# A change to a kernel

A Trainium2 kernel in raw Bass. Each change is traced through the code before it is run; then its result is given, and at the end why.

## The inputs

From the reference program:

~~~python
D_MODEL = 1024
BATCH = 1
SEQ = 256
DEPTH = 2
D_MIX = D_MODEL
D_FF = 2816
NSA_HEADS = 8
NSA_KV_GROUPS = 2
NSA_HEAD_DIM = 64
NSA_GROUP_SIZE = NSA_HEADS // NSA_KV_GROUPS
NSA_OUT = NSA_HEADS * NSA_HEAD_DIM
NSA_KV_DIM = NSA_KV_GROUPS * NSA_HEAD_DIM
CMP_BLOCK = 32
CMP_STRIDE = 16
SLC_BLOCK = 64
SLC_TOPK = 8
WINDOW = 512
Q_BLOCK = 128
POOL_WINDOWS = (2, 4, 8, 16)
POOL_GROUPS = 4
POOL_GROUP_DIM = 64
POOL_DIM = POOL_GROUPS * POOL_GROUP_DIM
GLA_HEADS = 4
GLA_KEY_DIM = 32
GLA_VAL_DIM = 64
GLA_GATE_RANK = 16
GLA_TAU = 16.0
GLA_CHUNK = 64
GLA_QK = GLA_HEADS * GLA_KEY_DIM
GLA_OUT = GLA_HEADS * GLA_VAL_DIM
IN_SPLITS = (NSA_OUT, NSA_KV_DIM, NSA_KV_DIM, NSA_KV_DIM, NSA_KV_DIM, NSA_KV_DIM, NSA_KV_DIM,
             3 * NSA_HEADS, POOL_DIM, GLA_QK, GLA_QK, GLA_OUT, GLA_GATE_RANK, GLA_OUT)
D_IN = NSA_OUT + 6 * NSA_KV_DIM + 3 * NSA_HEADS + POOL_DIM + 2 * GLA_QK + 2 * GLA_OUT + GLA_GATE_RANK
ALPHA = (2.0 * DEPTH) ** 0.25
LN_EPS = 1e-5
def setup_inputs(seed=0):
    out = dict(first_inputs(seed))
    for name, value in second_inputs(seed + 1).items():
        if name != "x":
            out[name + "_2"] = value
    return out
def setup_inputs(seed=0):
    import zlib
    import numpy as np
    out = dict(_drawn_inputs(seed))
    spreads = {}
    factors = {'cmp_pe': 3.684,
     'gla_ba': 3.363,
     'gla_norm_g': 3.501,
     'ada_b_2': 2.834,
     'ln_mix_b_2': 3.331,
     'ln_ffn_g_2': 8.388,
     'ln_ffn_b_2': 9.415,
     'mlstm_conv_b_2': 4.379,
     'mlstm_norm_w_2': 35.122,
     'mlstm_skip_2': 42.294,
     's5_lambda_re_2': 64.0,
     's5_lambda_im_2': 54.36,
     's5_b_re_2': 47.824,
     's5_b_im_2': 63.448,
     's5_c_re_2': 63.232,
     's5_c_im_2': 49.792,
     's5_log_dt_2': 40.752,
     's5_b_glu_2': 23.86,
     'ln_mix_g_2': 3.007}
    for name, (base, spread) in spreads.items():
        noise = np.random.default_rng([zlib.crc32(name.encode()), seed]).standard_normal(out[name].shape)
        drawn = base * np.exp(spread * noise) if base else spread * noise
        out[name] = __import__('jax').numpy.asarray(drawn.astype(out[name].dtype))
    for name, factor in factors.items():
        out[name] = (out[name] * factor).astype(out[name].dtype)
    return out
~~~

## The kernel

This version passes the check below. Parts that the changes do not touch are left out, as marked.

~~~python
from contextlib import ExitStack
import numpy as np
import concourse.bass as bass
from concourse import mybir
F32 = mybir.dt.float32
F32R = mybir.dt.float32r
U32 = mybir.dt.uint32
ALU = mybir.AluOpType
ACT = mybir.ActivationFunctionType
AX_X = mybir.AxisListType.X
P = 128
SEQ = 256
NT = SEQ // P
D = 1024
KD = D // P
DEPTH = 2
D_FF = 2816
CHUNK = 512
CHUNKS = [(c, min(CHUNK, D_FF - c)) for c in range(0, D_FF, CHUNK)]
NC = len(CHUNKS)
NG = NC * NT
# ... lines 22 to 34 left out
D_IN = sum(n for _, n in IN_SIZES)
# ... lines 36 to 48 left out
def shape_constants():
# ... lines 50 to 53 left out
    parts["ident"] = (p == f)
    parts["ones"] = np.ones((P, P))
# ... lines 56 to 90 left out
        self.sem, self.value = sem, 0
# ... lines 92 to 98 left out
        self.sem, self.names = sem, list(names)
# ... lines 100 to 106 left out
    def after(self, name, rep=0):
# ... lines 108 to 110 left out
        self.slot, self.landed, self.over, self.before = slot, landed, over, before
class Ring:
# ... lines 113 to 123 left out
        before, self.over[slot] = self.over[slot], [over, over]
        return Panel(slot, self.landed[slot][0], over, [b for i, b in enumerate(before) if b is not None and b not in before[:i]])
    def take_place(self, place, over):
        slot, at = divmod(place, 2)
        self.landed[slot][at] += 16
        before, self.over[slot][at] = self.over[slot][at], over
# ... lines 130 to 132 left out
        self.place, self.landed, self.before = place, landed, before
TAIL = SLOTS
UP_HALVES = 4 * NC - 2
MOD_LATE = {UP_HALVES - 1: NC - 2, UP_HALVES + 3: NC - 1}
# ... lines 137 to 140 left out
GATE_END = {(4 * c + 1 if c < NC - 1 else UP_HALVES - 2): c for c in range(NC)}
UP_END = {(4 * c + 3 if c < NC - 1 else UP_HALVES - 1): c for c in range(NC)}
# ... lines 143 to 146 left out
def build_program(nc, A, out, const_at, upto=None):
# ... lines 148 to 150 left out
def program(nc, A, out, const_at, stages, ctx):
    def sb(name, shape, dt=F32):
        return ctx.enter_context(nc.sbuf_tensor(name, shape, dt))
    def sem(name):
        return ctx.enter_context(nc.semaphore(name))
    psum = ctx.enter_context(nc.psum_tensor("psum", [P, 8, 512], F32))
    n_const = sum(n for _, n in const_at.values())
    consts = sb("consts", [P, n_const])
    def const(name):
        start, n = const_at[name]
        return consts[:, start:start + n]
    ident, ones = const("ident"), const("ones")
    x = sb("x", [P, NT, D])
    lnp = sb("lnp", [P, 3, D])
    bn = sb("bn", [P, NT, 2, 6])
    mv = sb("mv", [P, NT, 2])
    std = sb("std", [P, NT])
    rstd = sb("rstd", [P, NT])
    table_of = sb("table_of", [P, 1])
    eps = sb("eps", [P, 5])
    cols_a = sb("cols_a", [P, 120])
    cols_b = sb("cols_b", [P, 110])
    lam = sb("lam", [P, 96])
    pe_col = sb("pe_col", [P, DEPTH * 2, CMP_BLOCK])
    cond = sb("cond", [P, KD])
    w2bd = sb("w2bd", [P, DEPTH * 2, P])
    poolbd = sb("poolbd", [P, DEPTH * 2, P])
    gla_wa2 = sb("gla_wa2", [16, DEPTH, P])
    gla_norm = sb("gla_norm", [P, DEPTH, GLA_H * GLA_V])
# ... lines 180 to 189 stand in the diff
    y_dram = nc.dram_tensor("y_rows", [(EXPERTS - 1) * P, D], F32, kind="Internal").ap()
    rows_clear = sb("rows_clear", [P, 1])
    row_of_token = sb("row_of_token", [P, 2, NT], U32)
    ARENA = 18480
    places = (("ring", [P, SLOTS, SLOT]), ("tail", [P, HALF]), ("xT", [P, KD, SEQ]), ("z", [P, NT, D]), ("arena", [P, ARENA]))
    with ExitStack() as named:
        ring, tail, xT, z, arena = (named.enter_context(nc.sbuf_tensor(n, shape, F32)) for n, shape in places)
    ring_r, tail_r, xT_r, z_r, arena_r = (sb(n + "_r", shape, F32R) for n, shape in places)
# ... lines 198 to 211 left out
    cols_b_nat = cv.take(P)
    lam_nat = cv.take(P, parts=96)
    dt_nat = cv.take(2, parts=96)
    pe_nat = cv.take(DEPTH * 2, 2, HD, parts=CMP_BLOCK)
    ring_landed = [sem(f"ring_landed{i}") for i in range(SLOTS + 1)]
# ... lines 217 to 223 stand in the diff
    param_ready = sem("param_ready")
    dve_step, act_step, pool_step = sem("dve_step"), sem("act_step"), sem("pool_step")
    lnp_landed = sem("lnp_landed")
    first_tile_done = sem("first_tile_done")
    columns_done, x_columns = sem("columns_done"), sem("x_columns")
# ... lines 229 to 231 left out
    var_ready, std_ready = sem("var_ready"), sem("std_ready")
    x_ready = sem("x_ready")
    x_turned, xT_ready = sem("x_turned"), sem("xT_ready")
    upper_ready, lower_ready, halves_used = sem("upper_ready"), sem("lower_ready"), sem("halves_used")
    xh_ready, xl_ready = sem("xh_ready"), sem("xl_ready")
# ... lines 237 to 244 stand in the diff
    chosen, ranked, over_ready = sem("chosen"), sem("ranked"), sem("over_ready")
    x_stored, indexed, index_ready, rows_landed = sem("x_stored"), sem("indexed"), sem("index_ready"), sem("rows_landed")
    pick_ready, gathered, xg_ready = sem("pick_ready"), sem("gathered"), sem("xg_ready")
    xu_ready, xgh_ready = sem("xu_ready"), sem("xgh_ready")
    spread_ready, spread_turned, spread_copied = sem("spread_ready"), sem("spread_turned"), sem("spread_copied")
# ... lines 250 to 295 left out
    def s5_pe_order():
        names = []
        for n in range(S5_UNITS + 1):
            k, odd = divmod(n, 2)
# ... lines 300 to 323 left out
    def s5_dve_order():
        names = ["k_zero"]
        for n in range(S5_UNITS):
            k, odd = divmod(n, 2)
# ... lines 328 to 336 left out
    s5A = Events(sem("s5_act"), ["dt", "mag", "abs", "cos", "mag2", "phase0", "abs0", "rot0"] + [f"bt{i}" for i in range(4)] + s5_act_order() +
                 ["ones", "bias", "up0", "up1", "up2", "gelu1", "xh1", "up3", "sig00", "sig01"] +
# ... lines 339 to 390 left out
    def landed_half(pn, e=None):
        slot, at = divmod(pn.place, 2)
        n = pn.landed if e is None else e * STRIDE["landed"][slot][at] + pn.landed
        return (ring_landed, half_landed)[at][slot], n
    def place(pn, of=None):
        slot, at = divmod(pn.place, 2)
# ... lines 397 to 402 left out
        for dst, src in pieces:
            sp.dma_start(dst, src).then_inc(ring_landed[pn.slot], 16)
    def load_half(sp, pn, src, e=None):
# ... lines 406 to 412 left out
    cols_b_at = dict(ada_b=0, c=96, pool_scale=104, gla_ba=108)
# ... lines 414 to 416 left out
    def start_sp(sp):
        sp.dma_start(ident, A["consts"][:, 0:P]).then_inc(consts_landed, 16)
        sp.dma_start(x[:, :, :], A["x"].rearrange("b (t p) d -> p (b t) d", p=P)).then_inc(x_landed, 16)
    def start_act(act):
        def load(dst, src):
            load_param(act, params_landed, NPARAM, dst, src)
        load(cols_b_nat[0:96, :], A["ada_b_2"].rearrange("l (r p) -> (l r) p", p=P))
        load(cols_b_nat[96:104, :], A["c_2"].rearrange("b (r p) -> (b r) p", p=P))
        load(cols_b_nat[104:108, :], A["pool_scale"].rearrange("l (r p) -> (l r) p", p=P))
        load(cols_b_nat[108:110, :], A["gla_ba"])
        load(cols_a_nat[0:64, :], A["mlstm_conv_w_2"].rearrange("l k (r p) -> (l k r) p", p=P))
        load(cols_a_nat[64:80, :], A["mlstm_conv_b_2"].rearrange("l (r p) -> (l r) p", p=P))
        load(cols_a_nat[80:96, :], A["mlstm_norm_w_2"].rearrange("l (r p) -> (l r) p", p=P))
        load(cols_a_nat[96:112, :], A["mlstm_skip_2"].rearrange("l (r p) -> (l r) p", p=P))
        load(cols_a_nat[112:120, :], A["s5_d_2"].rearrange("l (r p) -> (l r) p", p=P))
        load(lam_nat[0:32, :], A["s5_lambda_re_2"].rearrange("l (s g) p -> (l s) (g p)", g=2))
        load(lam_nat[32:64, :], A["s5_lambda_im_2"].rearrange("l (s g) p -> (l s) (g p)", g=2))
    def columns_sp(sp):
        def load(dst, src):
            load_param(sp, params_landed, NPARAM, dst, src)
        load(dt_nat[64:96, :], A["s5_log_dt_2"].rearrange("l (s g) -> (l s) g", g=2))
        for i in range(2):
            load(pe_nat[:, :, i, :], A["cmp_pe"].rearrange("l v j d -> j (l v) d"))
    def mix_params_sp(sp):
# ... lines 441 to 451 stand in the diff
            load(poolbd[half, :, half], A["pool_w"].rearrange("l (t h) i o -> h i (l t) o", h=2)[i])
        load(gla_wa2[:, :, :], A["gla_wa2"].rearrange("l r n -> r l n"))
        for l in range(DEPTH):
            load(gla_norm[:, l, :], A["gla_norm_g"][l].partition_broadcast(P))
    def second_params_sp(sp):
        def load(dst, src):
            load_param(sp, second_params_landed, NSECOND, dst, src)
        for i, name in enumerate(("mlstm_wq_2", "mlstm_wk_2", "mlstm_wv_2")):
            load(qkv_w[:, i, :, :], A[name][0].rearrange("(t n) i o -> (n i) t o", n=P // QKV_BLOCK))
        load(gate_w[:, :, :], rows(A["mlstm_w_gates_2"][0]))
        load(gate_b[:, :], A["mlstm_b_gates_2"][0].partition_broadcast(P))
        load(router[:, :, :], rows(A["moe_router_2"][0]))
    def columns_act(act):
        act.wait_ge(param_cols, 4)
        act.copy(cols_a[:, :], psum[:, 0, 0:120]).then_inc(param_ready, 1)
        act.copy(cols_b[:, :], psum[:, 1, 0:110]).then_inc(param_ready, 1)
        act.copy(lam[:, :], psum[:, 2, 0:96]).then_inc(param_ready, 1)
        act.copy(pe_col[:, :, :], psum[:, 3, 0:4 * CMP_BLOCK].rearrange("p (v j) -> p v j", v=4)).then_inc(param_ready, 1)
        act.wait_ge(param_ready, 4)
        act.activation(cond[:, :], cols_b[:, 96:104], ACT.Silu).then_inc(param_ready, 1)
# ... lines 472 to 481 stand in the diff
        dve.memset(eps[:, 4:5], ROUND)
        dve.memset(eps[:, 2:3], RMS_EPS).then_inc(param_rows, 1)
    def columns_dve(dve):
        dve.wait_ge(params_landed, NPARAM[0])
        dve.tensor_copy(lam_nat[64:96, :].rearrange("s (g p) -> s g p", g=2),
                        dt_nat[64:96, :].unsqueeze(2).to_broadcast([32, 2, S5_P])).then_inc(param_rows, 1)
    def start_pe(pe):
        pe.wait_ge(consts_landed, 16)
        for _ in range(8):
            pe.matmul(psum[:, 4, 0:P], ident, ident, start=True, stop=True)
# ... lines 492 to 494 left out
    def columns_pe(pe):
        pe.wait_ge(params_landed, NPARAM[0])
        pe.wait_ge(param_rows, 2)
        pe.transpose(psum[:, 0, 0:120], cols_a_nat[0:120, :], ident[0:120, 0:120]).then_inc(param_cols, 1)
        pe.transpose(psum[:, 1, 0:110], cols_b_nat[0:110, :], ident[0:110, 0:110]).then_inc(param_cols, 1)
        pe.transpose(psum[:, 2, 0:96], lam_nat[:, :], ident[0:96, 0:96]).then_inc(param_cols, 1)
        for v in range(4):
            last = pe.transpose(psum[:, 3, v * CMP_BLOCK:(v + 1) * CMP_BLOCK],
                                pe_nat[:, v, :, :].rearrange("j a d -> j (a d)"), ident[0:CMP_BLOCK, 0:CMP_BLOCK])
        last.then_inc(param_cols, 1)
    def turn_x(pe, q, t):
# ... lines 506 to 508 left out
        for b in range(2):
# ... lines 510 to 513 left out
            for k in range(4):
                last = pe.transpose(psum[:, 2 * t + b, k * P:(k + 1) * P],
                                    x[:, t, (4 * b + k) * P:(4 * b + k + 1) * P], ident)
# ... lines 517 to 524 left out
    def modulate(eng, q, i):
        l, w = divmod(q - 6, 2)
        t, b = divmod(i, 2)
        eng.wait_ge(x_turned, 4 * q + i + 1)
        for k in range(4):
            dst, src = xT[:, 4 * b + k, t * P:(t + 1) * P], psum[:, i, k * P:(k + 1) * P]
            scale, shift = (mod_col[:, l, 3 * w + v, 4 * b + k:4 * b + k + 1] for v in (1, 0))
            if eng is nc.scalar:
                last = eng.activation(dst, src, ACT.Identity, scale=scale, bias=shift)
            else:
# ... lines 535 to 541 stand in the diff
        modulate(nc.vector, q, 3)
    def split_xT_dve(dve, q, t):
        for b in range(2):
            i = 2 * t + b
            part = slice(4 * b, 4 * b + 4), slice(t * P, (t + 1) * P)
            dve.wait_ge(xT_ready, 4 * q + i + 1)
# ... lines 548 to 553 left out
        part = slice(t * P, (t + 1) * P)
        dve.wait_ge(xh_ready, NT * n + t + 1)
        dve.tensor_tensor(xT_r[:, :, part], xT[:, :, part], xh[:, t, :, :], ALU.subtract).then_inc(xl_ready, 2)
    def keep_busy(pe, at, times):
        for _ in range(times):
            pe.matmul(psum[:, at, :], ones, const("bands")[:, 0:512], start=True, stop=True)
    def wait_xT(pe, q):
        pe.wait_ge(xT_ready, 4 * q + 4)
    def ln_pool(pool, m):
# ... lines 563 to 571 left out
        pool.dma_start(lnp[:, 0, :], g.partition_broadcast(P)).then_inc(lnp_landed, 16)
        pool.dma_start(lnp[:, 1, :], b.partition_broadcast(P)).then_inc(lnp_landed, 16)
        if m >= 6:
            pool.wait_ge(gate_stored, 16 * 8)
            pool.dma_start(lnp[:, 2, :], gate_dram[m - 6].partition_broadcast(P)).then_inc(lnp_landed, 16)
    def lnp_count(m):
        return 16 * (2 * (m + 1) + max(0, m - 5))
    def ln_dve(dve, step, m, source, ready, between=None, measured=None, own=None):
# ... lines 580 to 583 left out
        def residual(t):
# ... lines 585 to 588 left out
            if m >= 6:
                dve.tensor_tensor(z[:, t, :], y, lnp[:, 2, :], ALU.mult).then_inc(*step.one())
# ... lines 591 to 601 left out
        def center(t):
            dve.scalar_tensor_tensor(z[:, t, :], z[:, t, :], mv[:, t, 0:1], lnp[:, 0, :], ALU.subtract,
                                     ALU.mult).then_inc(*step.one())
        def scale(t):
# ... lines 606 to 609 left out
            dve.scalar_tensor_tensor(x[:, t, :], z[:, t, :], rstd[:, t:t + 1], lnp[:, 1, :], ALU.mult,
                                     ALU.add).then_inc(x_ready, 1)
        def measured_half(t, i):
            cols = slice(i * CHUNK, (i + 1) * CHUNK)
            y = source(t)[:, cols]
            if m >= 6:
                dve.tensor_tensor(z[:, t, cols], y, lnp[:, 2, cols], ALU.mult).then_inc(*step.one())
# ... lines 617 to 622 left out
        def scale_halves(t):
# ... lines 624 to 627 left out
            for i, signal in enumerate((x_columns, x_ready)):
                cols = slice(i * CHUNK, (i + 1) * CHUNK)
                dve.scalar_tensor_tensor(x[:, t, cols], z[:, t, cols], rstd[:, t:t + 1], lnp[:, 1, cols], ALU.mult,
# ... lines 631 to 658 left out
    def ln_act(act, m, t):
        half = m in (0, 2, 3, 5)
        if m == 0 and t == 0:
            act.wait_ge(param_rows, 1)
        act.wait_ge(var_ready, NT * m + t + 1)
        act.activation(std[:, t:t + 1], mv[:, t, 1:2], ACT.Sqrt,
                       bias=eps[:, 0:1] if half else eps[:, 1:2]).then_inc(std_ready, 1)
# ... lines 666 to 676 left out
    ada_acc = cv.take(CHUNK)
    ada_w = cv.take(2, KD, CHUNK // 2)
    ada_w_end = cv.at
    cv = Carve(ada_w_end - 2 * HALF)
    y_sum = cv.take(NT, D)
    y_end = cv.at
    late_gate = cv.take(NT, EXPERTS + 1)
# ... lines 684 to 690 stand in the diff
    hT_slots, hTl_slots = cv.take(FT, P), cv.take(FT, P)
    xg = cv.take(KD, P)
    xu = Carve(cv.at).take(KD, P)
    xgl = cv.take(KD, P)
    cv = Carve(cv.at)
# ... lines 696 to 704 left out
    class Pass:
        def __init__(self, key, tiles=NT, e=None):
# ... lines 707 to 711 left out
            self.first = key * NG if e is None else e * (NC * tiles) + 5 * NG
# ... lines 713 to 721 left out
        def banks(self, c, t):
            b = 2 * self.tiles * ((c + 1) % 2) + 2 * t
            return psum[:, b, :], psum[:, b + 1, :]
        def groups(self, c):
            return self.first + self.tiles * (c + 1)
        def before(self, g, lag=2):
            v = self.first + (g - lag + 1)
            return v if not isinstance(v, int) or v > 0 else None
    def half_of(i):
        if i < UP_HALVES:
            c, j = divmod(i, 4)
            return ("g", c, j) if j < (2 if c < NC - 1 else 1) else ("u", c, j - (2 if c < NC - 1 else 1))
        return "d", 2 * (i - UP_HALVES), 0
    def ffn_sp(sp, key, wg, wu, wd, e=None):
        for i in range(FFN_HALVES):
# ... lines 737 to 739 left out
            else:
                c0, w = CHUNKS[c]
                k = slice(j * KD // 2, (j + 1) * KD // 2) if c < NC - 1 else slice(0, KD)
# ... lines 743 to 745 left out
                columns_sp(sp)
            if (key, i) == (0, 5):
                mix_params_sp(sp)
            if (key, i) == (1, 5):
                second_params_sp(sp)
# ... lines 751 to 757 stand in the diff
            lhs, lhs_low = parts
            pe.matmul(dst, lhs_low, rhs, start=start, stop=False)
            pe.matmul(dst, lhs, rhs, start=False, stop=False)
            return pe.matmul(dst, lhs, rhs_low, start=False, stop=stop)
        def two(dst, parts, rhs, start):
# ... lines 763 to 765 left out
        def half_up(i):
# ... lines 767 to 769 left out
            k0, nk = (4 * j, 4) if c < NC - 1 else (0, KD)
# ... lines 771 to 774 left out
            if tiles == 1 and i < 2:
                dst = r.banks(c, 0)[0][:, 0:w]
# ... lines 777 to 787 left out
            for t in range(tiles):
                dst = r.banks(c, t)[0 if is_gate else 1][:, 0:w]
# ... lines 790 to 792 left out
            for t in range(tiles):
                dst = r.banks(c, t)[0 if is_gate else 1][:, 0:w]
# ... lines 795 to 797 left out
        def opening():
# ... lines 799 to 804 left out
            def products(i, t, x_part, w_parts, start=False, stop=False):
                dst = r.banks(0, t)[i // 2][:, 0:w]
# ... lines 807 to 913 left out
        def turn(c):
            for t in range(tiles):
                g = tiles * c + t
                pe.wait_ge(h_ready, r.first + (g + 1))
                for f in range(CHUNKS[c][1] // P):
# ... lines 919 to 938 stand in the diff
                c = i // 4
                if tiles == NT and e is not None and c == 0:
                    pe.wait_ge(moe_added, e + 1)
                if c >= 2:
# ... lines 943 to 948 stand in the diff
            if r.n == 0 and i == 0:
                pe.wait_ge(xl_ready, 4)
            if i == 4 and r.n == 0:
                pe.wait_ge(param_ready, 4)
            if r.n is not None and r.n > 0 and i < 3:
                if i == 0:
                    opening()
            elif r.n is not None and i >= FFN_HALVES - UPPERS:
                if i == FFN_HALVES - 1:
                    last_halves()
            else:
                (half_up if i < UP_HALVES else half_down)(i)
# ... lines 961 to 966 stand in the diff
                mod(MOD_LATE[i])
            if i == 2 and r.n == 0:
                columns_pe(pe)
            if i == 4 * 2 + 3 and tiles == 1 and r.last:
                turn_spread(pe)
            if i == 4 * 3 + 1 and tiles == 1 and not r.last:
                index_pe(pe, e + 1)
# ... lines 974 to 977 left out
        if has_mod:
            pe.wait_ge(mod_ready, (r.n + 1) * NC)
    def upper_act(act, r, i):
        act.wait_ge(*landed_half(PN[r.key, i], r.e))
        before = PN[r.key, "upper"][i // 2].before if r.e is None and i < UPPERS else []
# ... lines 983 to 998 left out
    def ffn_act(act, r):
        tiles = r.tiles
        def silu(c):
            w = CHUNKS[c][1]
            for t in range(tiles):
# ... lines 1004 to 1009 left out
                act.activation(act_g[:, g % 2, 0:w], r.banks(c, t)[0][:, 0:w], ACT.Silu).then_inc(act_ready, 1)
        def copy_h(c):
            nf = CHUNKS[c][1] // P
            for t in range(tiles):
                act.wait_ge(h_turned, r.first + (tiles * c + t + 1))
                act.copy(r.hT[:, 4 * c:4 * c + nf, t * P:(t + 1) * P],
                         r.banks(c, t)[0][:, 0:nf * P].rearrange("p (f n) -> p f n", f=nf)).then_inc(hT_ready, 1)
        for i in range(FFN_HALVES):
# ... lines 1018 to 1030 left out
            if i == UP_HALVES + 1:
                copy_h(NC - 1)
# ... lines 1033 to 1050 left out
    def ffn_dve(dve, step, r):
        tiles = r.tiles
        def hidden(c):
# ... lines 1054 to 1056 left out
            for t in range(tiles):
# ... lines 1058 to 1062 left out
                dve.tensor_tensor(h[:, g % 2, 0:w], act_g[:, g % 2, 0:w], r.banks(c, t)[1][:, 0:w], ALU.mult)\
                   .then_inc(h_ready, 1)
        def lower_h(c):
            nf = CHUNKS[c][1] // P
            for t in range(tiles):
                part = slice(4 * c, 4 * c + nf), slice(t * P, (t + 1) * P)
                dve.wait_ge(hT_ready, r.first + (tiles * c + t + 1))
                dve.tensor_tensor(r.hTl[:, part[0], part[1]],
                                  r.banks(c, t)[0][:, 0:nf * P].rearrange("p (f n) -> p f n", f=nf),
                                  r.hT[:, part[0], part[1]], ALU.subtract).then_inc(hL_ready, 1)
        has_mod = r.n is not None and r.n < 4
        for i in range(FFN_HALVES):
            if i == UP_HALVES - 1 and r.e is None:
                lower_h(NC - 2)
# ... lines 1077 to 1084 left out
            elif r.e is not None:
                with dve.If(r.e < EXPERTS - 1):
                    lower_dve(dve, r.next(), i + 2 - FFN_HALVES)
            if i - 1 in GATE_END and GATE_END[i - 1] > 0 or i == UP_HALVES + 1:
                c = GATE_END[i - 1] - 1 if i - 1 in GATE_END else NC - 1
                if i != UP_HALVES - 1 or r.e is not None:
# ... lines 1091 to 1096 stand in the diff
                if has_mod and i in MOD_LATE:
                    mod_out(dve, r.n, MOD_LATE[i], mod_sums(r, MOD_LATE[i]))
                hidden(UP_END[i])
                if has_mod:
                    ada(dve, step, r.n, UP_END[i], 0)
                    ada(dve, step, r.n, UP_END[i], 1)
# ... lines 1103 to 1120 left out
    def ada(dve, step, n, c, j):
        i = n * NC + c
        if i == 0 and j == 0:
            dve.wait_ge(param_ready, 5)
        if i > 0 and j == 0:
            dve.wait_ge(mod_done, i)
        dve.wait_ge(ada_landed[j], 16 * (i + 1))
        sums = ada_acc[:, j * (CHUNK // 2):(j + 1) * (CHUNK // 2)]
        for k in range(KD):
            src = ada_w[:, j, k, :]
            if k == 0:
                ins = dve.tensor_scalar(sums, src, cond[:, k:k + 1], None, ALU.mult)
            else:
                ins = dve.scalar_tensor_tensor(sums, src, cond[:, k:k + 1], sums, ALU.mult, ALU.add)
            if k < KD - 1:
                ins.then_inc(*step.one())
                dve.wait_ge(*step.now())
# ... lines 1138 to 1157 stand in the diff
            if i > 0:
                pool.wait_ge(ada_ready, 2 * i - 1 + j)
            c0 = a * CHUNK + j * (CHUNK // 2)
            pool.dma_start(ada_w[:, j, :, :], rows(A["ada_w_2"][l])[:, :, c0:c0 + CHUNK // 2]).then_inc(ada_landed[j], 16)
    def gate_pool(pool, n):
        for c in range(NC):
            i = n * NC + c
            if c == 0:
                load_ada(pool, i)
            if c < NC - 1:
# ... lines 1168 to 1178 stand in the diff
    vv = cv.take(2, NT, P)
    gates = cv.take(NT, 3 * HEADS)
    zc = cv.take(2, 2, SEQ)
    g1 = cv.take(2, CMP_STRIDE)
    g1rep = cv.take(HEADS, CMP_STRIDE)
# ... lines 1184 to 1264 left out
    def mix_pe(pe, l, q):
# ... lines 1266 to 1294 left out
        def turn_p(i):
            t, b, r0, nr, nk, at = unit(i)
            pe.wait_ge(*mixV.after(f"p{i}", l))
            for g in range(GROUPS):
                for j in range(nr):
                    for kt in range(t + 1):
                        from_, to = g * CHUNK + j * nk + kt * P, kt * nr * P + j * P
                        mm = pe.transpose(bank(at + g)[:, to:to + P], p_sb[:, i % 2, from_:from_ + P], ident)
# ... lines 1303 to 1353 left out
        for t in range(NT):
            mm = pe.transpose(bank(5)[:, t * P:(t + 1) * P], gl_kd[:, t * P:(t + 1) * P], ident)
# ... lines 1356 to 1367 left out
        for n, dst in enumerate((half(5, 1), half(4, 0), half(5, 0))):
# ... lines 1369 to 1401 left out
        for v in range(2):
            for j in range(CMP_BLOCK):
                late, pos = divmod(j, CMP_STRIDE)
# ... lines 1405 to 1458 left out
        for t in range(NT):
            mm = pe.transpose(bank(2)[:, t * P:(t + 1) * P], pc[:, t, :, :].rearrange("p h n -> p (h n)"), ident)
        mm.then_inc(*mixP.inc("pcT", l))
        pe.wait_ge(*mixA.after("pcT", l))
        for t in range(NT):
            for j in range(2):
                mm = pe.transpose(bank(2)[:, (2 * t + j) * P:(2 * t + j + 1) * P], oC[:, t, j * P:(j + 1) * P], ident)
# ... lines 1466 to 1479 left out
    def mix_act(act, step, l):
# ... lines 1481 to 1487 left out
        act.activation(gl_abs, gl_abs, ACT.Ln, bias=1.0).then_inc(*mixA.inc("ln1", l))
# ... lines 1489 to 1513 left out
        act.activation(ss_std[:, :, :], ss[:, :, :], ACT.Sqrt, bias=eps[:, 2:3], scale=1.0 / GLA_V)\
           .then_inc(*mixA.inc("ss_std", l))
        def exps(i):
            t, b, r0, nr, nk, at = unit(i)
            act.wait_ge(*mixV.after(f"m{i}", l))
            for g in range(GROUPS):
                for j in range(nr):
                    u = g * nr + j
                    ins = act.activation(p_sb[:, i % 2, u * nk:(u + 1) * nk], bank(at + g)[:, j * nk:(j + 1) * nk], ACT.Exp,
                                         bias=nmax[:, i, u:u + 1], accum_out=rsum[:, i, u:u + 1])
# ... lines 1524 to 1556 left out
        for i in range(2):
            ins = act.mul(xh[:, :, 4 + i, :], bank(0)[:, i * SEQ:(i + 1) * SEQ].rearrange("p (t n) -> p t n", t=NT), cols_b[:, 104 + 2 * l + i:105 + 2 * l + i])
# ... lines 1559 to 1571 left out
    def mix_dve(dve, step, l):
# ... lines 1573 to 1579 left out
        dve.tensor_scalar(gl_min, bank(0)[:, SEQ:2 * SEQ], cols_b[:, 108 + l:109 + l], None, ALU.add)\
# ... lines 1581 to 1714 left out
        for i in range(2):
            ins = dve.scalar_tensor_tensor(xT_r[:, 4 + i, :].rearrange("p (t n) -> p t n", t=NT),
                                           bank(0)[:, i * SEQ:(i + 1) * SEQ].rearrange("p (t n) -> p t n", t=NT),
                                           cols_b[:, 104 + 2 * l + i:105 + 2 * l + i], xh[:, :, 4 + i, :], ALU.mult, ALU.subtract)
# ... lines 1719 to 1734 left out
    def mix_pool(pool, step, l):
# ... lines 1736 to 1739 left out
        pool.tensor_copy(ident_r, ident)
# ... lines 1741 to 1868 left out
    def mlstm_pe(pe):
# ... lines 1870 to 1932 left out
        for j in range(8):
            t, c4 = divmod(j, 4)
# ... lines 1935 to 1952 left out
        pe.matmul(bank(7)[:, f0 + ML_HEADS:f0 + 2 * ML_HEADS], ones, logf[:, 0, :], start=True, stop=False)
# ... lines 1954 to 1957 left out
        for j in range(NP2):
# ... lines 1959 to 1962 left out
            if j == 5:
                pe.wait_ge(*mlV.after("diag"))
                for t, to in enumerate((4, 7)):
                    mm = pe.matmul(bank(to), ones, diag[:, t, :, :].rearrange("p h n -> p (h n)"), start=True, stop=True)
# ... lines 1967 to 1977 left out
        for t in range(NT):
# ... lines 1979 to 1981 left out
            for i in range(ML_HEADS * (t + 1)):
                mm = pe.transpose(ml_turned(t)[:, i * P:(i + 1) * P], sd[t][:, i * P:(i + 1) * P], ident)
# ... lines 1984 to 1994 left out
        def turn_h(t, i):
            pe.wait_ge(*(mlV.after(f"hn{t}") if i < 2 else mlV.after(f"hs{t}{i - 2}")))
            for c in range(4):
                ct = 4 * i + c
                mm = pe.transpose(bank(4 * t + i % 2)[:, c * P:(c + 1) * P], hn[:, t, ct * P:(ct + 1) * P], ident)
# ... lines 2000 to 2002 left out
        def high_out(t, i):
            pe.wait_ge(*mlA.after(f"yh{t}{i}"))
            for k in range(4):
                j, at = divmod(k, 2)
# ... lines 2007 to 2014 left out
        def low_out(t, i):
# ... lines 2016 to 2019 left out
            for k, half in order:
                j, at = divmod(k, 2)
# ... lines 2022 to 2047 left out
    def mlstm_act(act, step):
# ... lines 2049 to 2055 left out
        for j in range(NP2):
# ... lines 2057 to 2061 left out
            for i in (2 * j, 2 * j + 1):
                ins = act.activation(xc[:, i, :], xc[:, i, :], ACT.Silu, bias=col_a("conv_b", i))
# ... lines 2064 to 2071 left out
        act.activation(logf[:, :, :], logf[:, :, :], ACT.Ln, bias=1.0).then_inc(*mlA.inc("ln1"))
# ... lines 2073 to 2076 left out
        for t in range(NT):
            nk = P * (t + 1)
            act.wait_ge(*mlV.after(f"m{t}"))
            for hh in range(ML_HEADS):
                ins = act.activation(sd[t][:, hh * nk:(hh + 1) * nk], sd[t][:, hh * nk:(hh + 1) * nk], ACT.Exp,
                                     bias=ml_neg[:, t, hh:hh + 1])
# ... lines 2083 to 2093 left out
        def deviation(t):
            act.wait_ge(*mlV.after(f"mv{t}"))
            act.activation(ml_std[:, t, :], ml_v2[:, t, :], ACT.Sqrt, bias=eps[:, 1:2]).then_inc(*mlA.inc(f"hstd{t}"))
# ... lines 2097 to 2109 left out
    def mlstm_dve(dve, step):
# ... lines 2111 to 2168 left out
        def copy_v(j):
            t, c4 = divmod(j, 4)
# ... lines 2171 to 2189 left out
        for t in range(NT):
            ins = dve.tensor_tensor(diag[:, t, :, :], ident.unsqueeze(1).to_broadcast([P, ML_HEADS, P]),
# ... lines 2192 to 2222 left out
        def moments(n):
            t, hh = divmod(n, ML_HEADS)
# ... lines 2225 to 2317 left out
        for i, part in enumerate(("re", "im")):
# ... lines 2319 to 2322 left out
    def s5_discrete_act(act):
# ... lines 2324 to 2329 left out
        act.activation(l_cos, l_cos, ACT.Sin, scale=-TURN, bias=eps[:, 3:4]).then_inc(*s5A.inc("cos"))
# ... lines 2331 to 2364 left out
    def s5_scale_b_dve(dve, step, piece):
# ... lines 2366 to 2369 left out
        later, part = divmod(piece, 2)
# ... lines 2371 to 2376 left out
        ins = dve.tensor_tensor(wide[:, part, :, :, :], b_t1.unsqueeze(2).to_broadcast([P, S5_T, 2, S5_H]), own, ALU.mult)
# ... lines 2378 to 2386 left out
    def s5_unit(n):
        k, u = divmod(n, 2)
# ... lines 2389 to 2395 left out
    def s5_sp(sp):
        sp.wait_ge(halves_used, 5 * FFN_HALVES)
        for i, part in enumerate(("re", "im")):
# ... lines 2399 to 2404 left out
        for i in range(4):
            h_, value = divmod(i, 2)
# ... lines 2407 to 2432 left out
    def s5_angles(act, k):
        if k > 0:
            act.wait_ge(*s5A.after(f"rot{k - 1}"))
        for j in range(QUAD):
            turns = turn[:, QUAD * k + j:QUAD * k + j + 1]
            act.activation(phase[:, j, :], steps, ACT.Identity, scale=turns)
            ins = act.activation((whole if k > 0 else whole_first)[:, j, :], steps, ACT.Identity, scale=turns, bias=eps[:, 4:5])
# ... lines 2440 to 2444 left out
    def s5_rotations(act, k):
# ... lines 2446 to 2453 left out
        act.activation(r[:, 0, :, :], r[:, 0, :, :], ACT.Sin, scale=-TURN, bias=eps[:, 3:4]).then_inc(*s5A.inc(f"rot{k}"))
    def s5_copy_b(act, i):
        act.wait_ge(*s5P.after(f"bt{i}"))
        half, which = divmod(i, 4)
        act.copy(BT[:, which // 2, which % 2, 4 * half:4 * half + 4, :], bank(turned_b(i)).rearrange("p (k n) -> p k n", n=P))\
           .then_inc(*s5A.inc(f"bt{i}"))
    def s5_act(act, step):
# ... lines 2461 to 2498 left out
        act.copy(glu_ones, ones[0:1, :]).then_inc(*s5A.inc("ones"))
        act.wait_ge(bias_landed, 16)
        act.copy(bias_hi, z_row[0:1, :]).then_inc(*s5A.inc("bias"))
# ... lines 2502 to 2516 left out
        part = slice(k1 - KD // 2, k1)
# ... lines 2518 to 2537 left out
    def s5_dve(dve, step):
# ... lines 2539 to 2586 left out
        dve.wait_ge(*s5A.after("bias"))
# ... lines 2588 to 2595 left out
    def gated_dve(dve, step, h_, t):
# ... lines 2597 to 2602 left out
        link(dve.tensor_tensor(gate, gate, lnp[:, 2, cols], ALU.mult))
# ... lines 2604 to 2618 left out
    def turn_b(pe, i):
        half, which = divmod(i, 4)
        for k in range(4):
            s0 = QUAD * (4 * half + k)
            mm = pe.transpose(bank(turned_b(i))[:, k * P:(k + 1) * P],
                              (b_wide, b_next)[which // 2][:, which % 2, s0:s0 + QUAD, :, :].rearrange("p s g h -> p (s g h)"),
                              ident)
# ... lines 2626 to 2629 left out
    def s5_pe(pe):
# ... lines 2631 to 2652 left out
        def turn_c(k):
# ... lines 2654 to 2658 left out
            for i in range(2):
                mm = pe.transpose(bank(7)[:, i * P:(i + 1) * P], c_nat[:, i, k, :], ident)
# ... lines 2661 to 2671 left out
        def inputs(n):
            k, u = divmod(n, 2)
# ... lines 2674 to 2687 left out
        for n in range(S5_UNITS + 1):
            k, odd = divmod(n, 2)
# ... lines 2690 to 2708 left out
        def biased(p, t):
            h_, is_value = divmod(p, 2)
# ... lines 2711 to 2753 left out
    def route_pe(pe, q):
# ... lines 2755 to 2767 left out
        pe.matmul(bank(6)[:, EXPERTS:2 * EXPERTS], ones, r_sel[:, 0, :], start=True, stop=False)
        pe.matmul(bank(6)[:, EXPERTS:2 * EXPERTS], const("upto"), r_sel[:, 1, :], start=False, stop=True)
        for t in range(NT):
            mm = pe.matmul(bank(6)[:, 2 * EXPERTS:3 * EXPERTS], ones, r_sel[:, t, :], start=t == 0, stop=t == NT - 1)
# ... lines 2772 to 2856 left out
    def turn_rows(pe, e):
        pe.wait_ge(rows_landed, 16 * e)
        for k in range(KD):
            mm = pe.transpose(bank(6 + k // 4)[:, (k % 4) * P:(k % 4 + 1) * P], x_rows[:, k * P:(k + 1) * P], ident)
# ... lines 2861 to 2870 left out
    def gathered_dve(dve, e, parts=(0, 1), ready=None):
        dve.wait_ge(*((gathered, e + 1) if ready is None else ready))
        for part in parts:
            for k in range(4 * part, 4 * part + 4):
                ins = dve.tensor_scalar(xu[:, k, :], bank(6 + k // 4)[:, (k % 4) * P:(k % 4 + 1) * P],
                                        mod_col[:, 1, 4, k:k + 1], mod_col[:, 1, 3, k:k + 1], ALU.mult, ALU.add)
            ins.then_inc(xu_ready, 1)
    def gathered_act(act, e, parts=(0, 1)):
        for part in parts:
# ... lines 2880 to 2882 left out
        for part in parts:
# ... lines 2884 to 2886 left out
    def turn_spread(pe):
        pe.wait_ge(spread_ready, 1)
        pe.wait_ge(xg_ready, 2 * EXPERTS)
        for t in range(NT):
            mm = pe.transpose(bank(6)[:, t * P:(t + 1) * P], spread[:, t, :], ident)
# ... lines 2892 to 2903 left out
        for i, dst in enumerate((z, y_sum)):
# ... lines 2905 to 2911 left out
    def summed_dve(dve, piece):
        t, which = divmod(piece, 3)
# ... lines 2914 to 2916 left out
        elif which == 1:
            dve.wait_ge(sums_ready, 3 * t + 1)
            ins = dve.tensor_tensor(z[:, t, :], z[:, t, :], lnp[:, 2, :], ALU.mult)
# ... lines 2920 to 2960 left out
    def last_dve(dve, step):
# ... lines 2962 to 2974 left out
        def center(t):
            dve.wait_ge(var_ready, NT * 9 + t + 1)
            dve.scalar_tensor_tensor(z[:, t, :], z[:, t, :], mv[:, t, 0:1], lnp[:, 0, :], ALU.subtract, ALU.mult)\
               .then_inc(*step.one())
        def scale(t):
            dve.wait_ge(std_ready, NT * 9 + t + 1)
            link(dve.reciprocal(rstd[:, t:t + 1], std[:, t:t + 1]))
            dve.scalar_tensor_tensor(x[:, t, :], z[:, t, :], rstd[:, t:t + 1], lnp[:, 1, :], ALU.mult, ALU.add)\
               .then_inc(x_ready, 1)
        for half in range(2):
            cols = slice(half * 512, (half + 1) * 512)
            dve.wait_ge(*((half_done, EXPERTS) if half == 0 else (halves_used, (5 + EXPERTS) * FFN_HALVES)))
            dve.tensor_tensor(y_scaled[:, cols], acc(0, half), lnp[:, 2, cols], ALU.mult).then_inc(last_scaled, 1)
# ... lines 2988 to 3082 left out
        for st, earlier, later in zip(stages, [""] + stages, stages[1:] + [""]):
# ... lines 3084 to 3163 left out
        for st, earlier, later in zip(stages, [""] + stages, stages[1:] + [""]):
# ... lines 3165 to 3232 left out
        for st, earlier, later in zip(stages, [""] + stages, stages[1:] + [""]):
# ... lines 3234 to 3275 left out
def prepare(nc, inputs, upto=None):
    const_at, consts = shape_constants()
    arrays = {"in_" + name: np.ascontiguousarray(inputs[name]) for name in INPUTS}
    arrays["in_consts"] = consts
    A = {name[3:]: nc.dram_tensor(name, a.shape, mybir.dt.from_np(a.dtype), kind="ExternalInput").ap()
         for name, a in arrays.items()}
# ... lines 3282 to 3291 left out
~~~

## The check

Each version is built for the chip and then run in the instruction-level simulator with its race detector on. The run must end, and the outputs must be finite and agree with the reference within bounds. A version can fail by a data race, a semaphore race, a deadlock, NaN or inf, wrong values, a read of memory that it has not written, or a refusal by the build. The simulator fills memory that was never written with NaN and refuses most reads of bytes that still belong to an earlier tile. The race detector takes semaphore waits and drains, with what follows from them, as order. Queue order serves between TensorE's matmuls and transposes, except in the row-tile case below; on another engine it does not order a compute instruction's write after an earlier compute instruction's read, whatever the distance. It also counts as data races, when nothing orders them, two engines on one PSUM bank and 32-partition quadrant, reads included; two matmuls from different row tiles of one tiling mode into one bank and quadrant; and two Pool instructions in which different Q7 cores both read or both write the same 16 partitions, the cores being counted from each operand's start partition. A wait on an engine's compute instruction covers its earlier compute instructions. Most reads of SBUF or PSUM bytes last written under another tensor's name are refused, padding included.

## Change 1, to the kernel above

~~~diff
--- before.py
+++ after.py
@@ -180,10 +180,11 @@
     qkv_w = sb("qkv_w", [P, 3, ML_T, QKV_BLOCK])
     gate_w = sb("gate_w", [P, 3 * ML_T, 2 * ML_HEADS])
     gate_b = sb("gate_b", [P, 2 * ML_HEADS])
-    one_row = sb("one_row", [P, 7])
     over = sb("over", [1, 1], mybir.dt.int32)
     router = sb("router", [P, KD, EXPERTS])
     mod_col = sb("mod_col", [P, DEPTH, 6, KD])
+    mod_row = sb("mod_row", [P, 2, P])
+    mod_nat = sb("mod_nat", [64 + 6 * KD, P])
     token_of_slot = sb("token_of_slot", [P, 1], U32)
     x_dram = nc.dram_tensor("x_rows", [SEQ, D], F32, kind="Internal").ap()
     gate_dram = nc.dram_tensor("gate_rows", [4, D], F32, kind="Internal").ap()
@@ -217,7 +218,7 @@
     half_landed = [sem(f"half_landed{i}") for i in range(SLOTS - 1)]
     ring_freed = [sem(f"ring_freed{i}") for i in range(SLOTS + 1)]
     x_landed, consts_landed, params_landed = sem("x_landed"), sem("consts_landed"), sem("params_landed")
-    params_clear, row_clear = sem("params_clear"), sem("row_clear")
+    params_clear = sem("params_clear")
     mix_params_landed, second_params_landed = sem("mix_params_landed"), sem("second_params_landed")
     param_rows = sem("param_rows")
     param_cols = sem("param_cols")
@@ -237,8 +238,8 @@
     act_ready, h_ready = sem("act_ready"), sem("h_ready")
     h_turned, hT_ready, hL_ready = sem("h_turned"), sem("hT_ready"), sem("hL_ready")
     ada_landed = [sem(f"ada_landed{j}") for j in range(2)]
-    ada_ready, mod_done, mod_ready, gate_row_ready, gate_stored = (
-        sem("ada_ready"), sem("mod_done"), sem("mod_ready"), sem("gate_row_ready"), sem("gate_stored"))
+    ada_ready, mod_done, mod_ready, gate_stored = sem("ada_ready"), sem("mod_done"), sem("mod_ready"), sem("gate_stored")
+    mod_landed, mod_turned, mod_cols = sem("mod_landed"), sem("mod_turned"), sem("mod_cols")
     b_landed, c_landed, bias_landed = sem("b_landed"), sem("c_landed"), sem("bias_landed")
     route_done, routed, route_exp = sem("route_done"), sem("routed"), sem("route_exp")
     first_gathered = sem("first_gathered")
@@ -441,11 +442,11 @@
         def load(dst, src):
             load_param(sp, mix_params_landed, NMIX, dst, src)
         ada_b = A["ada_b_2"].rearrange("l (v r f n) -> l v f r n", v=6, f=4, n=P)
+        load(consts[:, P:], A["consts"][:, P:])
+        sp.wait_ge(params_clear, 3)
         for l in range(DEPTH):
             for w in range(2):
-                load(gate_rows[:, 4 * l + 2 * w:4 * l + 2 * w + 2, :], ada_b[l, 2 + 3 * w])
-        load(consts[:, P:], A["consts"][:, P:])
-        sp.wait_ge(params_clear, 2)
+                load(gate_rows[0:P:32, 4 * l + 2 * w:4 * l + 2 * w + 2, :], ada_b[l, 2 + 3 * w])
         for i in range(2):
             half = slice(i * HD, (i + 1) * HD)
             load(w2bd[half, :, half], A["cmp_w2"].rearrange("l v i o -> i (l v) o"))
@@ -472,10 +473,8 @@
     def start_pool(pool):
         pool.memset(w2bd[:, :, :], 0.0).then_inc(params_clear, 1)
         pool.memset(poolbd[:, :, :], 0.0).then_inc(params_clear, 1)
+        pool.memset(lnp[:, 2, :], 0.0).then_inc(params_clear, 1)
     def start_dve(dve):
-        dve.memset(one_row[:, :], 0.0).then_inc(row_clear, 1)
-        dve.wait_ge(row_clear, 1)
-        dve.memset(one_row[:, 3:4], 1.0)
         dve.memset(eps[:, 0:1], 4.0 * LN_EPS)
         dve.memset(eps[:, 1:2], LN_EPS)
         dve.memset(eps[:, 3:4], np.pi / 2)
@@ -535,7 +534,7 @@
                 last = eng.tensor_scalar(dst, src, scale, shift, ALU.mult, ALU.add)
         last.then_inc(xT_ready, 1)
     def modulate_act(act, q, t):
-        act.wait_ge(mod_ready, 24)
+        act.wait_ge(mod_cols, (q - 6) // 2 + 1)
         for i in ((0, 1), (2,))[t]:
             modulate(nc.scalar, q, i)
     def modulate_dve(dve, q):
@@ -684,7 +683,7 @@
     expert_gate = late_gate[:, :, 1:]
     route = cv.take(NT, 128)
     y_low_at = cv.at
-    gate_rows = lnp[0:4, 2, :].rearrange("p (a n) -> p a n", a=8)
+    gate_rows = lnp[:, 2, :].rearrange("p (a n) -> p a n", a=8)
     xh = z_r[:, :, :].rearrange("p t (k n) -> p t k n", k=KD)
     upper = [ring_r[:, 3, 0:HALF], ring_r[:, 3, HALF:], tail_r[:, :]]
     cv = Carve(of=arena_r)
@@ -751,7 +750,14 @@
     def mod_sums(r, c):
         if c >= NC - 2:
             return r.banks(NC - 1, 1)[1][:, (c - NC + 4) * P:(c - NC + 5) * P]
-        return r.banks(c, 0)[1]
+        return r.banks(c, 0)[1][:, 0:P]
+    def is_gate_piece(i):
+        return i % 12 // 2 in (2, 5)
+    def column_pieces(i):
+        return sum(not is_gate_piece(j) for j in range(i))
+    MOD_LAYER = {2: 0, 4: 1}
+    def mod_columns(r):
+        return r.banks(1, 0)[1][:, 2 * P:2 * P + 6 * KD]
     def ffn_pe(pe, r):
         key, e, tiles = r.key, r.e, r.tiles
         def three(dst, parts, rhs, rhs_low, start, stop):
@@ -919,20 +925,17 @@
                     mm = pe.transpose(r.banks(c, t)[0][:, f * P:(f + 1) * P], h[:, g % 2, f * P:(f + 1) * P], ident)
                 mm.then_inc(h_turned, 1)
         def mod(c):
-            l, a = divmod(r.n * NC + c, 12)
-            v, part = divmod(a, 2)
             dst = mod_sums(r, c)
             pe.wait_ge(ada_ready, 2 * (r.n * NC + c + 1))
             pe.wait_ge(mix_params_landed, NMIX[0])
-            if v in (2, 5):
-                pe.wait_ge(param_rows, 1)
-                for f in range(4):
-                    mm = pe.matmul(dst[0:4, :], one_row[:, 3 - f:7 - f], ada_acc[:, f * P:(f + 1) * P], start=f == 0, stop=f == 3)
-                mm.then_inc(mod_done, 1)
-            else:
-                for f in range(4):
-                    mm = pe.matmul(dst[:, f:f + 1], ada_acc[:, f * P:(f + 1) * P], ones[:, 0:1], start=True, stop=True)
-                mm.then_inc(mod_done, 1)
+            for f in range(4):
+                mm = pe.matmul(dst[32 * f:32 * f + 32, :], ones[:, 0:32], ada_acc[:, f * P:(f + 1) * P], start=True, stop=True)
+            mm.then_inc(mod_done, 1)
+        def turn_mod():
+            l = MOD_LAYER[r.n]
+            pe.wait_ge(mod_landed, 16 * column_pieces(12 * (l + 1)))
+            pe.transpose(mod_columns(r), mod_nat[64 * l:64 * l + 48, :], ident[64 * l:64 * l + 48, 64 * l:64 * l + 48])\
+              .then_inc(mod_turned, 1)
         has_mod = r.n is not None and r.n < 4
         for i in range(FFN_HALVES):
             if i < UP_HALVES and i % 4 == 0:
@@ -943,6 +946,8 @@
                     pe.wait_ge(hL_ready, r.groups(c - 2))
                     if has_mod:
                         pe.wait_ge(mod_ready, r.n * NC + c - 1)
+                    if r.n in MOD_LAYER and c == 3:
+                        pe.wait_ge(mod_cols, MOD_LAYER[r.n] + 1)
             if i >= UP_HALVES:
                 c = (i - UP_HALVES) // 2
                 pe.wait_ge(hL_ready, r.groups(max(c, NC - 2)) if tiles == NT and c < NC - 1 else r.groups(c))
@@ -961,6 +966,8 @@
             if i in GATE_END and GATE_END[i] > 0 or i == UP_HALVES:
                 c = GATE_END[i] - 1 if i in GATE_END else NC - 1
                 turn(c)
+                if r.n in MOD_LAYER and c == 1:
+                    turn_mod()
                 if has_mod and c < NC - 2:
                     mod(c)
             if has_mod and i in MOD_LATE:
@@ -1091,6 +1098,8 @@
                     lower_h(c)
                 if has_mod and c < NC - 2:
                     mod_out(dve, r.n, c, mod_sums(r, c))
+                if r.n in MOD_LAYER and c == 1:
+                    mod_columns_dve(dve, r)
             if has_mod and i - 1 in MOD_LATE and MOD_LATE[i - 1] == NC - 1:
                 mod_out(dve, r.n, NC - 1, mod_sums(r, NC - 1))
             if i in UP_END:
@@ -1138,20 +1147,28 @@
             else:
                 ins.then_inc(ada_ready, 1)
     def mod_out(dve, n, c, sums):
-        l, a = divmod(n * NC + c, 12)
+        i = n * NC + c
+        l, a = divmod(i, 12)
         v, part = divmod(a, 2)
-        i = n * NC + c
         dve.wait_ge(mod_done, i + 1)
-        if v in (2, 5):
+        if is_gate_piece(i):
             j = 2 * (2 * l + v // 3) + part
             if j == 0:
                 dve.wait_ge(mix_params_landed, NMIX[0])
-            dve.scalar_tensor_tensor(gate_rows[:, j, :], sums[0:4, :], 1.0, gate_rows[:, j, :], ALU.add, ALU.add)\
+            dve.scalar_tensor_tensor(gate_rows[:, j, :], sums, 1.0, gate_rows[:, j, :], ALU.add, ALU.add)\
                .then_inc(mod_ready, 1)
         else:
-            bias = cols_b[:, l * 48 + a * 4:l * 48 + a * 4 + 4]
-            dve.scalar_tensor_tensor(mod_col[:, l, v, part * 4:part * 4 + 4], sums[:, 0:4],
-                                     1.0 if v in (1, 4) else 0.0, bias, ALU.add, ALU.add).then_inc(mod_ready, 1)
+            k = column_pieces(i)
+            if k >= 2:
+                dve.wait_ge(mod_landed, 16 * (k - 1))
+            dve.tensor_copy(mod_row[:, k % 2, :], sums).then_inc(mod_ready, 1)
+    def mod_columns_dve(dve, r):
+        l = MOD_LAYER[r.n]
+        dve.wait_ge(mod_turned, l + 1)
+        for v in (0, 1, 3, 4):
+            ins = dve.scalar_tensor_tensor(mod_col[:, l, v, :], mod_columns(r)[:, v * KD:(v + 1) * KD], 1.0 if v in (1, 4) else 0.0,
+                                           cols_b[:, l * 48 + v * KD:l * 48 + (v + 1) * KD], ALU.add, ALU.add)
+        ins.then_inc(mod_cols, 1)
     def load_ada(pool, i):
         l, a = divmod(i, 12)
         for j in range(2):
@@ -1168,11 +1185,14 @@
                 load_ada(pool, i + 1)
             l, a = divmod(i, 12)
             v, part = divmod(a, 2)
-            if v in (2, 5):
+            pool.wait_ge(mod_ready, i + 1)
+            if is_gate_piece(i):
                 j = 2 * (2 * l + v // 3) + part
-                pool.wait_ge(mod_ready, i + 1)
                 pool.dma_start(gate_dram[j // 2, part * CHUNK:(part + 1) * CHUNK].rearrange("(f n) -> f n", n=P),
-                               gate_rows[:, j, :]).then_inc(gate_stored, 16)
+                               gate_rows[0:P:32, j, :]).then_inc(gate_stored, 16)
+            else:
+                k = column_pieces(i)
+                pool.dma_start(mod_nat[l * 64 + a * 4:l * 64 + a * 4 + 4, :], mod_row[0:P:32, k % 2, :]).then_inc(mod_landed, 16)
     cv = Carve()
     qT = cv.take(REP, SEQ)
     kT = cv.take(2, SEQ)
~~~

### Trace

1. The diff, in order.
   - Tensors: `one_row` goes; `mod_row` [128, 2, 128] and `mod_nat` [112, 128] arrive.
   - Semaphores: `row_clear` and `gate_row_ready` go; `mod_landed`, `mod_turned`, `mod_cols` arrive.
   - `mix_params_sp`: the constants load comes first, then a wait for `params_clear` 3, then gate biases into partitions 0, 32, 64, 96.
   - `start_pool` clears `lnp[:, 2, :]`; `start_dve` loses the `one_row` writes.
   - `modulate_act` waits on `mod_cols`; `gate_rows` spans 128 partitions.
   - `mod_sums` narrows to 128 columns; helpers and `mod_columns` (columns 256 to 303 of `banks(1, 0)[1]`) arrive.
   - `mod` writes four 32-partition outputs; `turn_mod` is new.
   - PE gains a `mod_cols` wait at c = 3 and a `turn_mod` call at c = 1; DVE gains `mod_columns_dve`.
   - `mod_out` copies column pieces to `mod_row[:, k % 2, :]`; `gate_pool` stores them to `mod_nat`.

2. Can the zero fill of `lnp[:, 2, :]` land after the bias loads? Pool adds its third increment of `params_clear` on that memset, and SP waits for 3 before any gate load. The w2bd and poolbd loads still stand behind the wait. DVE waits for all of `mix_params_landed` before j = 0, so both the zeros and the biases are ordered before its full 128-partition read. Closed by `sp.wait_ge(params_clear, 3)`.

3. Are the new matmuls legal? `ones[:, 0:32]` is K = 128, M = 32. The moving operand is 128 columns, and outputs start at partitions 0, 32, 64, 96. The Trainium skill's TensorE page puts the column tile at the output's start partition and allows these. Each matmul has start=True in its own quadrant, so no bit clearing crosses. `ones` lies in the constants loaded under `mix_params_landed`, which PE waits for. `ident` was loaded at the start. This closes.

4. Does the bank of `mod_columns` collide? NC is 6. For n = 2, c = 1, `turn(1)` has waited for `h_ready`, so the up products were read. PE then writes columns 256 to 303, followed by `mod(1)` in columns 0 to 127. DVE waits `mod_done` for the later matmul before it reads the bank, then `mod_turned`. The next PE use of this bank is chunk 3, where PE waits for `mod_ready` and now `mod_cols` 1. For n = 4 there is no `mod`; `mod_turned` 2 orders the DVE read and `mod_cols` 2 the chunk 3 write. The bank is protected.

5. Who reads `mod_col`? `modulate_act` waits `mod_cols` 1 or 2 for q = 6, 7 or 8, 9. DVE's own reads come behind `x_turned`, and PE had already waited for `mod_cols` at c = 3 of the pass. No count conflicts.

6. Piece counts. There are 24 pieces. Gate pieces are i % 12 in {4, 5, 10, 11}. Column pieces give `column_pieces(12)` = 8 and `column_pieces(24)` = 16. The totals awaited by `turn_mod` are 128 and 256. All eight layer 0 stores are behind `mod_ready` values 1 to 10, reached during n = 0 and 1. There is no cycle: at n = 2 these stores depend only on earlier work.

7. Double buffer `mod_row`. DVE's lines are `if k >= 2: dve.wait_ge(mod_landed, 16 * (k - 1))` and then the copy to half k % 2. Pool's are `pool.wait_ge(mod_ready, i + 1)` and a DMA with `.then_inc(mod_landed, 16)`.
   - k = 0: copy to half 0, `mod_ready` 1, DMA 0 issued.
   - k = 1: no wait on `mod_landed`; copy to half 1, `mod_ready` 2, DMA 1 issued.
   - k = 2: DVE waits `mod_landed` >= 16, meaning to have DMA 0 landed before it overwrites half 0.

8. Can increments of DMA 1 help meet that 16? Between DMA 0 and DMA 1, Pool waits on `ada_ready` and on `mod_ready` 2. These come from DVE sums and DVE copies, and neither depends on `mod_landed`. PE's `mod_done` does not depend on it either. So both DMAs may be in flight at once on one semaphore. The skill's DMA page says each DMA raises its semaphore by separate completions of up to 16 engines. It warns that two in flight sharing one semaphore let a wait pass before the earlier one has landed. It also says nothing orders DMAs across the engines, so the shared Pool queue is no help. For example, 12 completions from DMA 0 and 4 from DMA 1 make 16 while DMA 0 is still reading half 0. The later copy then overwrites it.

9. Does a middle trip differ? For k = 5 (i = 7) the wait is 64, meaning DMAs 0 to 3, while DMA 4 was issued after a copy whose wait was only 48. DMA 3 and DMA 4 overlap the same way. For k = 8 (i = 12, n = 2) the wait is 112 with DMA 7 possibly open. The final k = 15 waits 224 with DMA 14 open. Each of these waits is ambiguous.

10. Is the total wait in `turn_mod` sound? At n = 2, piece i = 12 is copied in chunk 0 handling, after a wait for 112 only, and its DMA 8 may be issued before PE reaches 128. DMA 7 may still be open, so 128 can also be met in part by DMA 8. At n = 4 the awaited 256 is the full total, so that one is exact.

11. Who writes all rows that `turn_mod` reads? It reads `mod_nat[64*l:64*l + 48, :]`. The stores cover rows a*4 to a*4 + 3 for a in 0 to 3 and 6 to 9. Gate pieces go to `gate_dram`, so rows 16 to 23 and 40 to 47 (plus 64 for layer 1) are written by no line of the diff, and the name is new. PE thus reads NaN fill there. DVE takes only v in (0, 1, 3, 4), so a pure move would confine it to unused columns, while a product with the identity would spread it over all 48. The Trainium skill describes a transpose as a matmul with transpose mode on, and does not say how NaN behaves. This is a second suspicion, possibly fatal, met in n = 2.

12. Does the gate store share the trouble? `gate_stored` is awaited only at 16 * 8, its total, so no partial count matters.

13. Weighing. The shared `mod_landed` is reached first, at k = 2 in the first pass. It does not rest on timing, since no printed wait orders one store's landing before the next store's issue. The unwritten rows of `mod_nat` come two passes later and depend on how the read is treated. The forecast is a semaphore race on `mod_landed`, with the unwritten rows as the chief alternative.

Verdict before the run: it fails with a semaphore race (chance of passing: 8 in 100).

### Result

The version passed the check. It also gave the right result on a Trainium2 chip.

## Why change 1 passed

A near version failed with a data race:

~~~text
PsumBankConflict: PSUM bank conflict (core 0): DVE READ(psum) and the earlier PE WRITE(psum) both use PSUM bank 1, partitions 0-31, and nothing orders them: the earlier instruction is PE instruction #2733 and engine DVE is only synchronized with PE instructions through #2732.
Prior Instruction I-10620 :  PE Matmult wait:S[mod_landed]>=128 out=[dt.float32@psum_set+768:[[4096, 128], [1, 48]]] in=[dt.float32@consts_set:[[3456, 48], [1, 48]], dt.float32@mod_nat_set:[[128, 48], [1, 128]]] start_tensor_calc=True stop_tensor_calc=True is_transpose=True tile_size=(64, 128) tile_position=(0, 0)  update:S[mod_turned]++1
[cut]
~~~

From that version to this one:

~~~diff
--- before.py
+++ after.py
@@ -967,8 +967,8 @@
                 c = GATE_END[i] - 1 if i in GATE_END else NC - 1
                 turn(c)
+                if r.n in MOD_LAYER and c == 1:
+                    turn_mod()
                 if has_mod and c < NC - 2:
                     mod(c)
-                if r.n in MOD_LAYER and c == 1:
-                    turn_mod()
             if has_mod and i in MOD_LATE:
                 mod(MOD_LATE[i])
~~~

The place easiest to break is PSUM bank 1. `banks(1, 0)[1]` holds both the sums of `mod(1)` (columns 0 to 127) and the transpose of `mod_columns` (columns 256 to 303). DVE reads the sums after `dve.wait_ge(mod_done, i + 1)`. Here `turn_mod()` precedes `mod(c)`, so that wait on the later matmul covers the transpose. This is the check's stated rule, and the TensorE page has MATMULs complete in program order.

The near version called `mod(c)` first. Its message names transpose #2733 and says DVE is synchronized only through #2732, likely the last matmul of `mod(1)`. `mod_turned` protects only the later read.

The shared `mod_landed` is held by another chain. Pool issues piece i's `load_ada` after the stores of pieces up to i - 2. DVE waits for that load's full `ada_landed` in `ada` before `mod_out` of piece i. The DMA page says all 16 engines post for SWDGE, each increment landing after that engine's earlier writes. So store k - 2 has landed before its half of `mod_row` is overwritten, even if the `mod_landed` count mixes two stores. Whether the checker reasons this way, no message shows.

The unwritten `mod_nat` rows reach only the columns of v = 2 and 5, which `mod_columns_dve` skips.

The trace in hindsight. Step 8 went wrong: "the shared Pool queue is no help" and the early overwrite that it concluded. It looked only for a wait between the two stores. It never asked what DVE had already waited for before the third copy.

The printed code shows it. `load_ada(pool, i + 1)` stands before the store of piece i. Then `dve.wait_ge(ada_landed[j], 16 * (i + 1))` runs in `ada` before `mod_out` of the same piece. For k = 2 the awaited count is 48 per half, and load 2 was issued after store 0.

Step 9 repeats the error, though its wait counts are right. DMA 3 and DMA 4 do not overlap: load 5 was issued after DMA 3, and DVE waits for that load in full before `mod_ready` reaches the 7 that DMA 4 needs. DMA 7 is likewise closed before the copy of k = 8, because load 12 follows it. Step 13 is therefore also wrong in saying that no printed wait orders one store's landing before the next store's issue, and its forecast rests on steps 8 and 9.

Step 10 fails likewise. `turn(1)` waits for `hidden(1)`, which follows `ada` of piece 12 on DVE. That piece's load was issued after the store of piece 9, the last column piece of layer 0.

Step 11 counted the unwritten rows correctly but left them as a possible fault. The passing version does read them, and the check accepted it. Step 4 found the bank's protection correctly.

To carry over. When two in-flight DMAs share a semaphore, also trace the waiting engine's earlier full-count waits on later SWDGE loads. When a second PE result joins a bank that DVE reads, check that the wait before the first read covers the PE instruction that writes it, or that PE waits for that read before it writes.
